# A change to a kernel

A Trainium2 kernel in Tile for eight cores. Each change is traced through the code before it is run; then its result is given, and at the end why.

## The inputs

From the reference program:

~~~python
D_MODEL = 2048
BATCH = 1
SEQ = 256
DEPTH = 2
N_MIXERS = 2
N_HEADS = 16
HEAD_DIM = D_MODEL // N_HEADS
Q_BLOCK = 128
CONV_WIDTH = 3
D_FF = 4 * D_MODEL
N_MOD = 6
RMS_EPS = 1e-6
FORGET_BIAS_CENTER = 3.0
kernel_name = 'fox_shortconv_hybrid_adaln'
_drawn_inputs = setup_float32
def setup_float32(seed: int = 0) -> dict:
    key = jax.random.key(0)
    ks = jax.random.split(key, 16)
    D = D_MODEL
    n_fox = (DEPTH + 1) // 2
    n_conv = DEPTH // 2
    nrm = lambda k, shape, fan_in, mult=1.0: jax.random.normal(k, shape, jnp.float32) * (mult * fan_in ** -0.5)
    return {
        'x': jax.random.normal(ks[0], (BATCH, SEQ, D), jnp.float32),
        'c': jax.random.normal(ks[1], (BATCH, D), jnp.float32),
        'ada_w': nrm(ks[2], (DEPTH, D, N_MOD * D), D, 0.5),
        'ada_b': 0.01 * jax.random.normal(ks[3], (DEPTH, N_MOD * D), jnp.float32),
        'norm_mix': 1.0 + 0.02 * jax.random.normal(ks[4], (DEPTH, D), jnp.float32),
        'norm_mlp': 1.0 + 0.02 * jax.random.normal(ks[5], (DEPTH, D), jnp.float32),
        'fox_w_in': nrm(ks[6], (n_fox, D, 3 * D + N_HEADS), D),
        'fox_b_f': FORGET_BIAS_CENTER + 0.1 * jax.random.normal(ks[7], (n_fox, N_HEADS), jnp.float32),
        'fox_w_out': nrm(ks[8], (n_fox, D, D), D),
        'conv_w_in': nrm(ks[9], (n_conv, D, 3 * D), D),
        'conv_w': nrm(ks[10], (n_conv, CONV_WIDTH, D), CONV_WIDTH),
        'conv_w_out': nrm(ks[11], (n_conv, D, D), D),
        'mlp_w_up': nrm(ks[12], (DEPTH, D, D_FF), D),
        'mlp_w_down': nrm(ks[13], (DEPTH, D_FF, D), D_FF),
        'final_norm': 1.0 + 0.02 * jax.random.normal(ks[14], (D,), jnp.float32),
    }
def setup_float32(seed=0):
    import zlib
    import numpy as np
    out = dict(_drawn_inputs(seed))
    spreads = {}
    factors = {'norm_mix': 4.547, 'norm_mlp': 4.27, 'fox_b_f': 64.0, 'final_norm': 7.657}
    for name, (base, spread) in spreads.items():
        noise = np.random.default_rng([zlib.crc32(name.encode()), seed]).standard_normal(out[name].shape)
        drawn = base * np.exp(spread * noise) if base else spread * noise
        out[name] = __import__('jax').numpy.asarray(drawn.astype(out[name].dtype))
    for name, factor in factors.items():
        out[name] = (out[name] * factor).astype(out[name].dtype)
    return out
def setup_inputs():
    return {k: jnp.asarray(v).astype(jnp.bfloat16) for k, v in setup_float32(0).items()}
~~~

## The kernel

This version passes the check below.

~~~python
from concourse import mybir
import concourse.bass as bass
from concourse.masks import make_identity
from concourse.libnrt import PhysicalAddress, logical_to_physical_core_id, get_dma_mask_from_physical
BF = mybir.dt.bfloat16
HF = mybir.dt.float16
F32 = mybir.dt.float32
U16 = mybir.dt.uint16
ALU = mybir.AluOpType
ACT = mybir.ActivationFunctionType
AX = mybir.AxisListType
GROUPS = [list(range(8))]
D = 2048
TH = 128
NH = 2
EPS = 1e-6
NEG = -1e30
RING = 16
DEPTH_Q = 4
FU = False
F0B = False
F1B = False
F2B = False
FY = False
def input_shard_spec():
    eight = ("core_a", "core_b", "hbm")
    return {
        "norm_mix": (None, eight),
        "norm_mlp": (None, eight),
        "final_norm": (eight,),
        "conv_w": (None, None, eight),
        "fox_w_out": (None, None, eight),
        "conv_w_out": (None, None, eight),
        "mlp_w_up": (None, None, eight),
        "mlp_w_down": (None, eight, None),
    }
class K:
    pass
def fused_send(tc, cc, sem, src_of, dst_of, then=None):
    same = True
    for arm in tc.SwitchCoreId([mybir.EngineType.Pool], n=256):
        me = arm.logical % 8
        base = arm.logical - me
        phys = [logical_to_physical_core_id(base + r, arm.node_id_4, trn_type="TRN2") for r in range(8)]
        mask = min(get_dma_mask_from_physical(arm.pa.phys, p) for p in phys)
        pas = [PhysicalAddress.from_phys(p) for p in phys]
        dst = [bass.Dst(dst_of(me), rid=pas[r].rid, pnc=pas[r].pnc, write_sem=sem.sem) for r in range(8)]
        if same:
            tr = [bass.RemoteDMATransfer(dma_engine_mask=mask, srcs=[src_of(0)], dsts=dst)]
        else:
            tr = [bass.RemoteDMATransfer(dma_engine_mask=mask, srcs=[src_of(r)], dsts=[dst[r]]) for r in range(8)]
        cc.remote_dma_fused(tr)
        if then is not None:
            then()
    return 64
def kernel(tc, ins, outs):
    nc = tc.nc
    out = outs[0]
    nc.scalar.preload_act_table_set("natural_log_exp_and_others")
    from contextlib import ExitStack
    with ExitStack() as es:
        cst = es.enter_context(tc.sbuf_pool(name="cst", bufs=1))
        ring = es.enter_context(tc.sbuf_pool(name="ring", bufs=RING))
        wk = es.enter_context(tc.sbuf_pool(name="wk", bufs=2))
        gp = es.enter_context(tc.sbuf_pool(name="gp", bufs=2))
        pmm = es.enter_context(tc.psum_pool(name="pmm", bufs=4))
        psm = es.enter_context(tc.psum_pool(name="psm", bufs=2))
        pat = es.enter_context(tc.psum_pool(name="pat", bufs=2))
        es.enter_context(tc.manual_schedule(engines={mybir.EngineType.PE, mybir.EngineType.DVE, mybir.EngineType.Activation}))
        def cols(ap2d, off, n):
            return ap2d[:, off:off + n].rearrange("(k p) f -> p k f", p=128)
        def dyn(ap2d, base, n=256):
            return ap2d[:, bass.ds(pid * n + base, n)].rearrange("(k p) f -> p k f", p=128)
        def ada_src(l, c):
            return dyn(ins["ada_w"][l], c * D)
        def up_src(l, j):
            return cols(ins["mlp_w_up"][l], 256 * j, 256)
        def down_src(l, j):
            return ins["mlp_w_down"][l][:, 512 * j:512 * j + 512].rearrange("(k p) f -> p k f", p=128)
        fw = ins["fox_w_in"][0]
        cw = ins["conv_w_in"][0]
        def make_plan(pid):
            A = lambda l, c: (("ada", l, c), ada_src(l, c))
            U = lambda l, j: (("up", l, j), up_src(l, j))
            Dn = lambda l, j: (("down", l, j), down_src(l, j))
            C = lambda i: (("conv", i), dyn(cw, i * D))
            F = lambda i: (("fox", i), dyn(fw, i * D))
            plan = [A(0, 0), A(0, 1), F(0), F(1), F(2), A(0, 2), A(0, 3), (("fox_out",), cols(ins["fox_w_out"][0], 0, 256)), A(0, 4)]
            plan += [U(0, j) for j in range(4)] + [A(0, 5)] + [Dn(0, j) for j in range(4)]
            plan += [A(1, 1), A(1, 0), C(1), C(2), C(0), A(1, 2), (("conv_out",), cols(ins["conv_w_out"][0], 0, 256)), A(1, 4), A(1, 3), (("g1x",), None)]
            plan += [U(1, j) for j in range(4)] + [A(1, 5)] + [Dn(1, j) for j in range(4)]
            return plan
        PRE = ["xt", "xn", "xnT", "hT"]
        state = K()
        state.next = 0
        state.done = 0
        W = {}
        dmas = []
        def throttle(inst, depth=DEPTH_Q):
            if len(dmas) >= depth:
                tc.add_manual_dep(inst.ins, dmas[-depth].ins.name,
                                  mybir.DependencyInfo(mybir.DependencyClass.Sync, mybir.DependencyReason.DATA),
                                  reason="bounded DMA queue")
            dmas.append(inst)
        def load_next():
            key, src = plan[state.next]
            state.next += 1
            if src is None:
                W[key] = ring.tile([128, 16, TH + 4], BF, name="g1x", tag="w")
                return
            kt, n = src.shape[1], src.shape[2]
            t = ring.tile([128, kt, n], BF, name="w", tag="w")
            step = kt // 4
            for i in range(4):
                throttle(nc.sync.dma_start(out=t[:, i * step:(i + 1) * step, :], in_=src[:, i * step:(i + 1) * step, :]),
                         3 if key == ("up", 0, 1) else DEPTH_Q)
            W[key] = t
        def pump():
            while state.next < len(plan) and state.next + len(PRE) < state.done + RING:
                load_next()
        used = set()
        def finish(key):
            used.add(key)
            order = PRE + [k for k, _ in plan]
            while state.done < len(order) and order[state.done] in used:
                state.done += 1
            pump()
        vec = cst.tile([48, 128], BF, name="vec")
        nc.vector.memset(vec[:], 0.0)
        ident_f = cst.tile([128, 128], F32, name="ident_f")
        make_identity(nc, ident_f[:])
        ident = cst.tile([128, 128], BF, name="ident")
        nc.vector.tensor_copy(ident[:], ident_f[:])
        ident_h = cst.tile([128, 128], HF, name="ident_h")
        nc.vector.tensor_copy(ident_h[:], ident_f[:])
        gpid = nc.gpsimd.partition_id()
        vpid = nc.vector.partition_id()
        tpid = nc.tensor.partition_id()
        cvec = cst.tile([16, 128], BF, name="cvec")
        xt = ring.tile([128, NH, D], BF, name="xt", tag="w")
        xn_t = ring.tile([128, NH, D], HF, name="xn", tag="w")
        xnT = ring.tile([128, 16, 256], HF, name="xnT", tag="w")
        hT = ring.tile([128, 16, 256], HF, name="hT", tag="w")
        xin = ins["x"][0]
        am = cst.tile([128, 40], BF, name="am")
        ag0 = cst.tile([128, 8, 40], BF, name="ag0")
        nc.sync.dma_start(out=cvec[:], in_=ins["c"].rearrange("o (k p) -> (o k) p", p=128))
        throttle(nc.sync.dma_start(out=xt[:, 0, :], in_=xin[0:TH, :]))
        pid = nc.sync.partition_id()
        plan = make_plan(pid)
        load_next()
        load_next()
        for i in range(2):
            throttle(nc.sync.dma_start(out=xt[:, 1, 1024 * i:1024 * i + 1024], in_=xin[TH:2 * TH, 1024 * i:1024 * i + 1024]))
        nc.gpsimd.dma_start(out=vec[24:28, :], in_=ins["norm_mix"].rearrange("l (b p) -> (l b) p", p=128))
        nc.gpsimd.dma_start(out=vec[28:32, :], in_=ins["norm_mlp"].rearrange("l (b p) -> (l b) p", p=128))
        nc.gpsimd.dma_start(out=vec[32:34, :], in_=ins["final_norm"].rearrange("(b p) -> b p", p=128))
        nc.gpsimd.dma_start(out=vec[34:40, :], in_=ins["conv_w"][0].rearrange("t (b p) -> (t b) p", p=128))
        for l in range(2):
            nc.gpsimd.dma_start(
                out=vec[12 * l:12 + 12 * l, :],
                in_=ins["ada_b"][l].rearrange("(c f) -> c f", f=D)[:, bass.ds(gpid * 256, 256)].rearrange("c (b p) -> c b p", p=128))
        NMIX, NMLP, NFIN, CONVW = 24, 28, 32, 34
        bft = cst.tile([128, 2], BF, name="bft")
        nc.gpsimd.dma_start(out=am[:, 8:40].rearrange("p (b f) -> p b f", b=2),
                            in_=fw[bass.ds(gpid * 256, 256), 3 * D:3 * D + 16].rearrange("(b p) f -> p b f", p=128))
        nc.gpsimd.dma_start(out=bft[:], in_=ins["fox_b_f"][:, bass.ds(gpid * 2, 2)].to_broadcast([128, 2]))
        load_next()
        load_next()
        load_next()
        pump()
        ones_f = cst.tile([128, 128], F32, name="ones_f")
        nc.vector.memset(ones_f[:], 1.0)
        ones_b = cst.tile([128, 1], BF, name="ones_b")
        nc.vector.memset(ones_b[:], 1.0)
        eps_t = cst.tile([128, 1], F32, name="eps_t")
        nc.vector.memset(eps_t[:], EPS)
        u0 = cst.tile([128, 256], BF, name="u0")
        nc.gpsimd.memset(u0[:], -1.0)
        nc.gpsimd.affine_select(out=u0[:], in_=u0[:], compare_op=ALU.is_ge, fill=0.0, base=0,
                                pattern=[[1, 256]], channel_multiplier=-1)
        u1 = cst.tile([128, 256], BF, name="u1")
        nc.gpsimd.memset(u1[:], -1.0)
        nc.gpsimd.affine_select(out=u1[:], in_=u1[:], compare_op=ALU.is_ge, fill=0.0, base=-128,
                                pattern=[[1, 256]], channel_multiplier=-1)
        mask_f = cst.tile([128, 128], F32, name="mask_f")
        nc.gpsimd.memset(mask_f[:], 0.0)
        nc.gpsimd.affine_select(out=mask_f[:], in_=mask_f[:], compare_op=ALU.is_ge, fill=NEG, base=0,
                                pattern=[[-1, 128]], channel_multiplier=1)
        mask = cst.tile([128, 128], BF, name="mask")
        nc.gpsimd.tensor_copy(mask[:], mask_f[:])
        cu = cst.tile([128, 2, 256 + 2], F32, name="cu")
        nc.gpsimd.memset(cu[:, :, 0:2], 0.0)
        cact = cst.tile([128, 16], HF, name="cact")
        def activate_c():
            pc = psm.tile([128, 16], BF, name="pc", tag="ps")
            nc.tensor.transpose(pc[:], cvec[:], ident[0:16, 0:16])
            cT = cst.tile([128, 16], F32, name="cT")
            nc.vector.tensor_copy(cT[:], pc[:])
            csg = cst.tile([128, 16], F32, name="csg")
            nc.scalar.activation(csg[:], cT[:], ACT.Exp, scale=-1.0)
            nc.vector.tensor_scalar(csg[:], csg[:], 1.0, None, op0=ALU.add)
            nc.vector.reciprocal(csg[:], csg[:])
            nc.vector.tensor_mul(cact[:], csg[:], cT[:])
        vT = cst.tile([128, 48], F32, name="vT")
        def vectors():
            pv = psm.tile([128, 48], BF, name="pv", tag="ps")
            nc.tensor.transpose(pv[:], vec[:], ident[0:48, 0:48])
            nc.vector.tensor_copy(vT[:], pv[:])
        mods = {}
        def warm(n, pool=None, tag="ps"):
            ps = (pool or psm).tile([128, 128], F32, name="warm", tag=tag)
            for i in range(n):
                nc.tensor.matmul(ps[:], ident[:], ident[:], start=True, stop=True)
        def ada(l, c, row=None, out=None):
            w = W[("ada", l, c)]
            ps = pmm.tile([128, 2], F32, name="pada", tag="mm") if (l, c) == (1, 5) else psm.tile([128, 2], F32, name="pada", tag="ps")
            for b in range(2):
                for k in range(16):
                    nc.tensor.matmul(ps[:, b:b + 1], w[:, k, b * 128:(b + 1) * 128], cact[:, k:k + 1],
                                     start=(k == 0), stop=(k == 15))
            m = cst.tile([128, 2], F32, name="mod%d%d" % (l, c)) if out is None else out
            if row is None or out is None:
                bias = vT[:, 12 * l + 2 * c:12 * l + 2 * c + 2] if row is None else bp1[:, row - NMIX:row - NMIX + 2]
                nc.vector.tensor_add(m[:, 0:2], ps[:], bias)
            else:
                for b in range(2):
                    nc.vector.tensor_scalar(m[:, b:b + 1], ps[:, b:b + 1], vT[:, row + b:row + b + 1],
                                            gb[:, row - NMIX + b:row - NMIX + b + 1], op0=ALU.mult, op1=ALU.add)
            mods[l, c] = m
            finish(("ada", l, c))
            return m if row is None else (m, row)
        gb = cst.tile([128, 2], F32, name="gb")
        bp1 = cst.tile([128, 8], F32, name="bp1")
        def gain_bias():
            for i, (l, c) in enumerate(((0, 1), (1, 1), (0, 4), (1, 4))):
                o = 12 * l + 2 * c
                nc.vector.tensor_scalar(bp1[:, 2 * i:2 * i + 2], vT[:, o:o + 2], 1.0, None, op0=ALU.add)
            nc.vector.tensor_mul(gb[:], bp1[:, 0:2], vT[:, NMIX:NMIX + 2])
        def exchange(dst, src, pattern, kind, h, fused=False):
            with tc.collective(replica_groups=GROUPS, shared_outs=[dst], sems=1, stream="h%d" % h) as cc:
                (r,) = cc.sems
                if fused and kind == "repeat":
                    if kind == "repeat":
                        inc = fused_send(tc, cc, r, lambda q: src, lambda me: dst[:, me])
                    else:
                        inc = fused_send(tc, cc, r, lambda q: src[:, q, :], lambda me: dst[:, me, :])
                else:
                    inc = cc.remote_dma_broadcast_einops(dst, src, remote_sem=r, **{kind: pattern})
                cc.wait_inc(r, inc, acquire=[dst])
        xinv = {}
        def xstats(h, part=None):
            if part == 1:
                nc.vector.tensor_scalar(xn_t[:, h, :], xt[:, h, :], xinv[h][:], None, op0=ALU.mult)
                return
            ssq = wk.tile([128, 1], F32, name="ssq")
            junk = gp.tile([128, D], BF, name="junk", tag="dsend")
            nc.scalar.activation(junk[:], xt[:, h, :], ACT.Square, accum_out=ssq[:])
            lnv = wk.tile([128, 1], F32, name="lnv")
            nc.scalar.activation(lnv[:], ssq[:], ACT.Ln, bias=eps_t[:], scale=1.0 / D)
            inv = wk.tile([128, 1], F32, name="inv")
            nc.scalar.activation(inv[:], lnv[:], ACT.Exp, scale=-0.5)
            xinv[h] = inv
            if part is None:
                xstats(h, 1)
        def xtrans(h):
            for g in range(2):
                pt = pmm.tile([128, 8, 128], HF, name="pt", tag="mm")
                for k in range(8):
                    nc.tensor.transpose(pt[:, k, :], xn_t[:, h, (8 * g + k) * 128:(8 * g + k + 1) * 128], ident_h[:])
                eng = nc.vector.tensor_copy if g == 0 else nc.scalar.copy
                eng(xnT[:, 8 * g:8 * g + 8, h * TH:(h + 1) * TH], pt[:])
        def hmod(h):
            ts = slice(h * TH, (h + 1) * TH)
            for k in range(16):
                r, b = divmod(k, 2)
                sc, sh0 = ag0[:, r, 2 * b:2 * b + 2].bitcast(F32), ag0[:, r, 4 + 2 * b:6 + 2 * b].bitcast(F32)
                if k % 4 == 3:
                    nc.gpsimd.tensor_scalar(hT[:, k, ts], xnT[:, k, ts], sc, sh0, op0=ALU.mult, op1=ALU.add)
                elif k % 2 == 0:
                    nc.vector.tensor_scalar(hT[:, k, ts], xnT[:, k, ts], sc, sh0, op0=ALU.mult, op1=ALU.add)
                else:
                    nc.scalar.activation(hT[:, k, ts], xnT[:, k, ts], ACT.Identity, scale=sc, bias=sh0)
        xres = [None, None]
        def residual():
            pr = pmm.tile([128, 2, 256], BF, name="pr", tag="mm")
            for h in range(NH):
                for b in range(2):
                    nc.tensor.transpose(pr[:, b, h * TH:(h + 1) * TH], xt[:, h, bass.ds(tpid * 256 + b * 128, 128)], ident[:])
            for h in range(NH):
                xres[h] = cst.tile([128, 2, TH], F32, name="xres0_%d" % h)
                nc.vector.tensor_copy(xres[h][:], pr[:, :, h * TH:(h + 1) * TH])
        qT = cst.tile([128, 2, 256], HF, name="qT", tag="qT")
        kT = cst.tile([128, 2, 256], HF, name="kT", tag="kT")
        vv = cst.tile([128, NH, 256], HF, name="vv", tag="vv")
        lfb = cst.tile([128, NH, 2, 2, 128], BF, name="lfb")
        def proj_qk(i, h, between=None):
            ts = slice(h * TH, (h + 1) * TH)
            w = W[("fox", i)]
            ps = pmm.tile([128, 2, TH], F32, name="pqk", tag="mm")
            for b in range(2):
                for k in range(16):
                    nc.tensor.matmul(ps[:, b, :], w[:, k, b * 128:(b + 1) * 128], hT[:, k, ts], start=(k == 0), stop=(k == 15))
                if b == 0 and between is not None:
                    between()
            if i == 0:
                nc.scalar.mul(qT[:, :, ts], ps[:], float(128 ** -0.5))
            else:
                nc.vector.tensor_copy(kT[:, :, ts], ps[:])
            if h == 1:
                finish(("fox", i))
        def proj_v(h):
            ts = slice(h * TH, (h + 1) * TH)
            w = W[("fox", 2)]
            ps = pmm.tile([128, 256], F32, name="pvv", tag="mm")
            for k in range(16):
                nc.tensor.matmul(ps[:], hT[:, k, ts], w[:, k, :], start=(k == 0), stop=(k == 15))
            nc.scalar.copy(vv[:, h, :], ps[:])
            if h == 1:
                finish("hT")
                finish(("fox", 2))
        def forget(h):
            ts = slice(h * TH, (h + 1) * TH)
            ps = psm.tile([128, 16], F32, name="pfg", tag="ps")
            for k in range(16):
                nc.tensor.matmul(ps[:], hT[:, k, ts], ag0[:, k // 2, 8 + 16 * (k % 2):24 + 16 * (k % 2)], start=(k == 0), stop=(k == 15))
            z = wk.tile([128, 2], F32, name="z")
            nc.vector.tensor_add(z[:], ps[:, bass.ds(vpid * 2, 2)], bft[:])
            az = wk.tile([128, 2], F32, name="az")
            nc.scalar.activation(az[:], z[:], ACT.Abs)
            nc.scalar.activation(az[:], az[:], ACT.Exp, scale=-1.0)
            nc.scalar.activation(az[:], az[:], ACT.Ln, bias=1.0)
            lf = wk.tile([128, 2], F32, name="lf")
            nc.vector.scalar_tensor_tensor(lf[:], z[:], 0.0, az[:], op0=ALU.min, op1=ALU.subtract)
            lw = lf[:].rearrange("p (b o) -> p b o", o=1).to_broadcast([128, 2, 128])
            nc.vector.tensor_copy(lfb[:, h, 0], lw)
            nc.vector.tensor_sub(lfb[:, h, 1], lw, lfb[:, h, 0])
        pn_, sc_ = {}, {}
        def scores(h):
            nk = (h + 1) * TH
            ts = slice(h * TH, (h + 1) * TH)
            sc_[h] = []
            for hd in range(2):
                s = pat.tile([128, 256], F32, name="psc", tag="pa")
                sc_[h].append(s)
                for e in range(2):
                    nc.tensor.matmul(s[:, 0:nk], lfb[:, 0, e, hd, :], u0[:, 0:nk], start=(e == 0), stop=False)
                    if h == 1:
                        nc.tensor.matmul(s[:, 0:nk], lfb[:, 1, e, hd, :], u1[:, 0:nk], start=False, stop=False)
                nc.tensor.matmul(s[:, ts], ident[:], mask[:], start=False, stop=False)
                nc.tensor.matmul(s[:, 0:nk], qT[:, hd, ts], kT[:, hd, 0:nk], start=False, stop=True)
        def softmax(h):
            nk = (h + 1) * TH
            mx = wk.tile([128, 2], F32, name="mx")
            pexp = wk.tile([128, 2, 256], HF, name="pexp")
            sm = wk.tile([128, 2], F32, name="sm")
            pn = wk.tile([128, 2, 256], HF, name="pn")
            for hd in range(2):
                s = sc_[h][hd]
                nc.vector.reduce_max(mx[:, hd:hd + 1], s[:, 0:nk], axis=AX.X)
                nc.vector.tensor_scalar(mx[:, hd:hd + 1], mx[:, hd:hd + 1], -1.0, None, op0=ALU.mult)
                nc.scalar.activation(pexp[:, hd, 0:nk], s[:, 0:nk], ACT.Exp, bias=mx[:, hd:hd + 1],
                                     accum_out=sm[:, hd:hd + 1])
            for hd in range(2):
                nc.vector.reciprocal(sm[:, hd:hd + 1], sm[:, hd:hd + 1])
                nc.vector.tensor_scalar(pn[:, hd, 0:nk], pexp[:, hd, 0:nk], sm[:, hd:hd + 1], None, op0=ALU.mult)
            pn_[h] = pn
        pTs_ = {}
        def ptrans(h):
            pn = pn_[h]
            pT = pat.tile([128, 2, 2, 128], HF, name="pTp", tag="pa")
            pTs = wk.tile([128, 2, 2, 128], HF, name="pTs")
            for hd in range(2):
                for kb in range(h + 1):
                    nc.tensor.transpose(pT[:, hd, kb, :], pn[:, hd, kb * TH:(kb + 1) * TH], ident_h[:])
            nc.vector.tensor_copy(pTs[:, :, 0:h + 1, :], pT[:, :, 0:h + 1, :])
            pTs_[h] = pTs
        def pv(h):
            pTs = pTs_[h]
            po = pat.tile([128, 2, TH], F32, name="po", tag="pa")
            for hd in range(2):
                for kb in range(h + 1):
                    nc.tensor.matmul(po[:, hd, :], vv[:, kb, hd * 128:(hd + 1) * 128], pTs[:, hd, kb, :],
                                     start=(kb == 0), stop=(kb == h))
            o = gp.tile([128, 2, TH], HF, name="osend", tag="osend")
            nc.vector.tensor_copy(o[:], po[:])
            return o
        sq_, ss_ = {}, {}
        def sumsq(h):
            ps = psm.tile([128, 1], F32, name="pss", tag="ps")
            for b in range(2):
                nc.tensor.matmul(ps[:], sq_[h][:, b, :], ones_b[:], start=(b == 0), stop=(b == 1))
            ss_[h] = ps
        msg_ = {}
        def mnew(h):
            msg_[h] = gp.tile([128, 2, TH + 4], BF, name="msg", tag="msg")
        def mshift(h, sh):
            nc.vector.tensor_copy(msg_[h][:, :, TH + 2:TH + 4], sh[:].rearrange("p (b o) -> p b o", o=1).to_broadcast([128, 2, 2]))
        def mscale(h, a, bs=(0, 1)):
            am_, row = a
            for b in bs:
                nc.vector.tensor_scalar(msg_[h][:, b, 2:TH + 2], xres[h][:, b, :], am_[:, b:b + 1], vT[:, row + b:row + b + 1],
                                        op0=ALU.mult, op1=ALU.mult)
        def residual_step(h, name, tag, gate, a, product):
            xn = cst.tile([128, 2, TH], F32, name=name, tag=tag)
            sq = wk.tile([128, 2, TH], BF, name="sq", tag="sq")
            old, xres[h], sq_[h] = xres[h], xn, sq
            for b in range(2):
                ps = pmm.tile([128, TH], F32, name="pres", tag="mm")
                product(b, ps)
                nc.vector.scalar_tensor_tensor(xn[:, b, :], ps[:], gate[:, b:b + 1], old[:, b, :], op0=ALU.mult, op1=ALU.add)
                nc.scalar.activation(sq[:, b, :], xn[:, b, :], ACT.Square)
                if a is not None:
                    mscale(h, a, (b,))
        def mfill(h):
            m = msg_[h]
            nc.vector.tensor_copy(m[:, :, 0:2].bitcast(F32), ss_[h][:].rearrange("p (b o) -> p b o", o=1).to_broadcast([128, 2, 1]))
            return m[:]
        def msend(h, fused=False):
            m = mfill(h)
            g = gp.tile([128, 16, TH + 4], BF, name="g%d" % h, tag="g")
            exchange(g[:].bitcast(U16).rearrange("p (r b) t -> p r b t", b=2), m.bitcast(U16), "R p b t -> S p R b t", "repeat", h, fused)
            return g
        def msg_tiles():
            gs = [gp.tile([128, 16, TH + 4], BF, name="g%d" % h, tag="g") for h in range(NH)]
            return gs, [g[:].bitcast(U16).rearrange("p (r b) t -> p r b t", b=2) for g in gs]
        def msg_in(cc, sem, h, gu):
            return cc.remote_dma_broadcast_einops(gu[h], mfill(h).bitcast(U16), remote_sem=sem, repeat="R p b t -> S p R b t")
        def inv_of(ssum):
            lnv = wk.tile([128, 1], F32, name="lnv2")
            n = ssum.shape[0]
            nc.scalar.activation(lnv[0:n], ssum, ACT.Ln, bias=eps_t[0:n], scale=1.0 / D)
            inv = wk.tile([128, 1], F32, name="inv2", tag="inv3", bufs=3)
            nc.scalar.activation(inv[0:n], lnv[0:n], ACT.Exp, scale=-0.5)
            return inv
        def token_inv(g):
            ss = wk.tile([128, 1], F32, name="ss")
            part = g[:].rearrange("p (r b) t -> p r b t", b=2)[:, :, 0, 0:2].bitcast(F32)
            nc.vector.reduce_sum(ss[:], part, axis=AX.XY)
            return inv_of(ss[:])
        def diag_inv(g, mid=None):
            inv = token_inv(g)
            if mid is not None:
                mid()
            dg = wk.tile([128, 128], F32, name="dg")
            nc.vector.tensor_scalar(dg[:], ident_f[:], inv[:], None, op0=ALU.mult)
            return dg
        def inv_bcast(dg, pool=None, tag="ps"):
            ps = (pool or psm).tile([128, 128], F32, name="pib", tag=tag)
            nc.tensor.matmul(ps[:], ones_f[:], dg[:], start=True, stop=True)
            ib = wk.tile([128, 128], F32, name="ib")
            nc.scalar.copy(ib[:], ps[:])
            return ib
        def mixer_out(key, src, gate, h, l, a=None):
            w = W[key]
            def product(b, ps):
                for k in range(16):
                    nc.tensor.matmul(ps[:], w[:, k, b * 128:(b + 1) * 128], src[:, k // 2, k % 2, :], start=(k == 0), stop=(k == 15))
            residual_step(h, "xmid%d_%d" % (l, h), "xmid%d" % h, gate, a, product)
            if h == 1:
                finish(key)
        def proj_mm(key, g, last, between=None):
            w = W[key]
            ps = []
            for b in range(2):
                ps.append(pmm.tile([128, TH + 1], F32, name="pup", tag="mm"))
                for k in range(16):
                    nc.tensor.matmul(ps[b][:], w[:, k, b * 128:(b + 1) * 128], g[:, k, 2:TH + 3],
                                     start=(k == 0), stop=(k == 15))
                if b == 0 and between is not None:
                    between()
            if last:
                finish(key)
            return ps
        def times_inv(ps, ib, name, then):
            t = wk.tile([128, 2, TH], F32, name=name)
            for b in range(2):
                nc.vector.tensor_mul(t[:, b, :], ps[b][:, 0:TH], ib[:])
                then(b, t[:, b, :], ps[b][:, TH:TH + 1])
        def up_evac(ps, ib, u, j):
            t2 = wk.tile([128, 2, TH], F32, name="t2")
            times_inv(ps, ib, "t1", lambda b, t, c: nc.vector.tensor_scalar(t2[:, b, :], t, c, 0.0, op0=ALU.add, op1=ALU.max))
            nc.scalar.activation(u[:, 2 * j:2 * j + 2, :], t2[:], ACT.Square)
        def down(l, h, j, u, s, last, t0=0, tn=TH, gates=None):
            w = W[("down", l, j)]
            for q in range(2):
                k0 = 4 * j + 2 * q
                if gates is None:
                    ps = pmm.tile([128, 2, TH], F32, name="pdn", tag="mm")
                for b in range(2):
                    po = pmm.tile([128, TH], F32, name="pdg", tag="mm") if gates is not None else ps[:, b, :]
                    for k in range(8):
                        nc.tensor.matmul(po[:, 0:tn], w[:, k, (2 * q + b) * 128:(2 * q + b + 1) * 128], u[:, k, t0:t0 + tn],
                                         start=(k == 0), stop=(k == 7))
                    if gates is None:
                        continue
                    gt = gates[:, k0 + b:k0 + b + 1]
                    if b == 0:
                        nc.scalar.activation(s[:, k0 + b, 0:tn], po[:, 0:tn], ACT.Copy, scale=gt)
                    else:
                        nc.vector.tensor_scalar(s[:, k0 + b, 0:tn], po[:, 0:tn], gt, None, op0=ALU.mult)
                if gates is None:
                    (nc.scalar.copy, nc.vector.tensor_copy)[q](s[:, k0:k0 + 2, 0:tn], ps[:, :, 0:tn])
            if last:
                finish(("down", l, j))
        def dsend(s, h, fused):
            rg = gp.tile([128, 8, 256], BF, name="rg%d" % h, tag="ex", bufs=4)
            exchange(rg[:], s[:].rearrange("p (r b) t -> p r (b t)", b=2), "R p S f -> S p R f", "rearrange", h, fused)
            return rg
        def reduce(l, h, rg, gate, a=None):
            def product(b, ps):
                for r in range(8):
                    nc.tensor.matmul(ps[:], ident[:], rg[:, r, b * TH:(b + 1) * TH], start=(r == 0), stop=(r == 7))
            residual_step(h, "xend%d_%d" % (l, h), "xend%d" % h, gate, a, product)
        cst_ = {}
        def conv_c(h, ps, ib):
            z = wk.tile([128, 2, TH], F32, name="czc")
            times_inv(ps, ib, "t1", lambda b, t, c: nc.vector.tensor_scalar(z[:, b, :], t, c, None, op0=ALU.add))
            cst_["z"] = z
        def conv_u(h, ps, ib):
            z = cst_["z"]
            o0 = h * TH
            times_inv(ps, ib, "t1", lambda b, t, c: nc.vector.scalar_tensor_tensor(
                cu[:, b, 2 + o0:2 + o0 + TH], t, c, z[:, b, :], op0=ALU.add, op1=ALU.mult))
            cst_["acc"] = wk.tile([128, 2, TH], F32, name="acc")
        def conv_taps(h):
            o0 = h * TH
            acc = cst_["acc"]
            for b in range(2):
                nc.scalar.activation(acc[:, b, :], cu[:, b, o0:o0 + TH], ACT.Copy, scale=vT[:, CONVW + b:CONVW + 1 + b])
            for t_ in (1, 2):
                for b in range(2):
                    nc.vector.scalar_tensor_tensor(acc[:, b, :], cu[:, b, o0 + t_:o0 + t_ + TH],
                                                   vT[:, CONVW + 2 * t_ + b:CONVW + 2 * t_ + b + 1],
                                                   acc[:, b, :], op0=ALU.mult, op1=ALU.add)
        def conv_b(h, ps, ib):
            y = gp.tile([128, 2, TH], BF, name="ysend", tag="osend")
            acc = cst_["acc"]
            t = wk.tile([128, 2, TH], F32, name="t1")
            for b in range(2):
                nc.vector.tensor_mul(t[:, b, :], ps[b][:, 0:TH], ib[:])
            for b in range(2):
                nc.vector.scalar_tensor_tensor(y[:, b, :], t[:, b, :], ps[b][:, TH:TH + 1], acc[:, b, :], op0=ALU.add, op1=ALU.mult)
            return y
        def ysend(h, y, fused):
            yg = gp.tile([128, 8, 2, TH], BF, name="yg%d" % h, tag="ex", bufs=4)
            exchange(yg[:], y[:], "R p b t -> S p R b t", "repeat", h, fused)
            return yg
        frow = cst.tile([128, 256], F32, name="frow")
        def row_diag(v):
            dgs = []
            for b in range(2):
                dgs.append(wk.tile([128, 128], F32, name="dgr", tag="dg"))
                nc.vector.tensor_scalar(dgs[b][:], ident_f[:], v[:, b:b + 1], None, op0=ALU.mult)
            return dgs
        def row_of(dgs):
            ps = pmm.tile([128, 2, 128], F32, name="prow", tag="mm")
            for b in range(2):
                nc.tensor.matmul(ps[:, b, :], ones_f[:], dgs[b][:], start=True, stop=True)
            return ps
        hl_ = {}
        def split_x(h):
            t = cst.tile([128, 2, 2, TH], BF, name="hl%d" % h, tag=("qT", "kT")[h])
            nc.vector.tensor_copy(t[:, 0], xres[h][:])
            nc.vector.tensor_sub(t[:, 1], xres[h][:], t[:, 0])
            hl_[h] = t
        acc_ = {}
        def start_acc(i, h, t0, tn):
            pool, tag = ((pat, "pa"), (psm, "ps"), (pmm, "mm"))[i]
            acc_[i] = [pool.tile([128, 128], F32, name="plr%d" % i, tag=tag) for _ in range(2)]
            for b in range(2):
                for e in range(2):
                    nc.tensor.matmul(acc_[i][b][0:tn, :], hl_[h][:, e, b, t0:t0 + tn], ident[:], start=(e == 0), stop=False)
        def last_reduce(rg, i, tn, wait):
            pss = acc_[i]
            wait()
            m = gp.tile([128, 256], BF, name="fmsg", tag="fmsg", bufs=3)
            ss = wk.tile([128, 2], F32, name="fss", bufs=3)
            for b in range(2):
                ps = pss[b]
                for r in range(8):
                    nc.tensor.matmul(ps[0:tn, :], rg[:, r, b, :], ident[:], start=False, stop=(r == 7))
                sq = wk.tile([128, 128], BF, name="fsq", tag="sq")
                nc.scalar.activation(sq[0:tn], ps[0:tn], ACT.Square, accum_out=ss[0:tn, b:b + 1])
                nc.vector.tensor_mul(m[0:tn, 128 * b:128 * b + 128], ps[0:tn], frow[0:tn, 128 * b:128 * b + 128])
            return m, ss
        def final_inv(tn, sg):
            ss = wk.tile([128, 1], F32, name="ssf", bufs=3)
            nc.vector.reduce_sum(ss[0:tn], sg[0:tn], axis=AX.XY)
            return inv_of(ss[0:tn])
        def final(row0, tn, g, cuts, split, inv):
            ot = ring.tile([128, 8, 256], BF, name="ot", tag="w")
            for q, (r0, r1) in enumerate(cuts):
                if q == 0 or r1 < 8:
                    nc.vector.tensor_scalar(ot[0:tn, r0:r1], g[0:tn, r0:r1, 0:256], inv[0:tn], None, op0=ALU.mult)
                else:
                    nc.scalar.activation(ot[0:tn, r0:r1], g[0:tn, r0:r1, 0:256], ACT.Copy, scale=inv[0:tn])
            for r0, r1 in (cuts if split else ((0, 8),)):
                nc.sync.dma_start(out=out[0, row0:row0 + tn, 256 * r0:256 * r1],
                                  in_=ot[0:tn, r0:r1].rearrange("p r f -> p (r f)"))
        activate_c()
        xstats(0)
        xtrans(0)
        vectors()
        gain_bias()
        ada(0, 0, None, am[:, 4:8].bitcast(F32))
        ada(0, 1, NMIX, am[:, 0:4].bitcast(F32))
        exchange(ag0[:].bitcast(U16), am[:].bitcast(U16), "R p f -> S p R f", "repeat", 0)
        warm(28)
        xstats(1, 0)
        hmod(0)
        xstats(1, 1)
        def second_half():
            xtrans(1)
            finish("xn")
            hmod(1)
            finish("xnT")
        def pv0():
            o = pv(0)
            late.append(fused_send(tc, cc, sems[2], lambda q: o[:], lambda me: og0[:, me]))
        late = []
        gs, gu = msg_tiles()
        og0, og1 = [gp.tile([128, 8, 2, TH], HF, name="og%d" % h, tag="ex", bufs=4) for h in range(NH)]
        cc_es = ExitStack()
        cc = cc_es.enter_context(tc.collective(replica_groups=GROUPS, shared_outs=gu + [og0[:], og1[:]], sems=4, stream="h1"))
        sems = list(cc.sems)
        proj_qk(0, 0, second_half)
        proj_qk(1, 0)
        forget(0)
        forget(1)
        residual()
        finish("xt")
        proj_qk(0, 1)
        scores(0)
        softmax(0)
        proj_v(0)
        ada(0, 2)
        ptrans(0)
        proj_qk(1, 1, pv0)
        scores(1)
        softmax(1)
        proj_v(1)
        ptrans(1)
        sh = ada(0, 3)
        o1 = pv(1)
        mnew(0)
        mshift(0, sh)
        cc.wait_inc(sems[2], late.pop(), acquire=[og0[:]])
        mixer_out(("fox_out",), og0, mods[0, 2], 0, 0)
        a = ada(0, 4, NMLP)
        mscale(0, a)
        sumsq(0)
        m0 = mfill(0).bitcast(U16)
        c0 = []
        cy = fused_send(tc, cc, sems[3], lambda q: o1[:], lambda me: og1[:, me],
                        lambda: c0.append(cc.remote_dma_broadcast_einops(gu[0], m0, remote_sem=sems[0], repeat="R p b t -> S p R b t")))
        c0 = c0[0]
        warm(24)
        mnew(1)
        mshift(1, sh)
        dgs = row_diag(vT[:, NFIN:NFIN + 2])
        cc.wait_inc(sems[3], cy, acquire=[og1[:]])
        mixer_out(("fox_out",), og1, mods[0, 2], 1, 0, a)
        prow = row_of(dgs)
        sumsq(1)
        c1 = msg_in(cc, sems[1], 1, gu)
        nc.vector.tensor_copy(frow[:], prow[:].rearrange("p b t -> p (b t)"))
        class MLP:
            def __init__(self, l):
                self.l = l
                self.us = [wk.tile([128, 8, TH], BF, name="u", tag="u") for _ in range(2)]
                self.ds = [gp.tile([128, 16, TH], BF, name="dsend", tag="dsend") for _ in range(2)]
                self.ib = [None, None]
            def up(self, h, j, g, last, between=None, mid=None, fill=None):
                if j == 0 and between is None:
                    dg = diag_inv(g)
                ps = proj_mm(("up", self.l, j), g, last, between)
                if j == 0 and between is not None:
                    dg = diag_inv(g, mid)
                if fill is not None:
                    fill()
                if j == 0:
                    self.ib[h] = inv_bcast(dg, *((pmm, "mm") if self.l else ()))
                up_evac(ps, self.ib[h], self.us[h], j)
            def down(self, h, j, last):
                down(self.l, h, j, self.us[h], self.ds[h], last)
            def send(self, h):
                return dsend(self.ds[h], h, False)
        M = MLP(0)
        g0, g1 = gs
        cc.wait_inc(sems[0], c0, acquire=[gu[0]])
        M.up(0, 0, g0, False)
        M.up(0, 1, g0, False)
        cc.wait_inc(sems[1], c1, acquire=[gu[1]])
        cc_es.close()
        M.up(1, 0, g1, True)
        M.up(1, 1, g1, True)
        for j in (2, 3):
            M.up(0, j, g0, False)
            M.up(1, j, g1, True)
        ada(0, 5)
        for j in range(4):
            M.down(0, j, False)
        rg0 = M.send(0)
        M.down(1, 0, True)
        M.down(1, 1, True)
        gs, gu = msg_tiles()
        g0, g1 = gs
        rg1 = gp.tile([128, 8, 256], BF, name="rg1", tag="ex", bufs=4)
        yg0 = gp.tile([128, 8, 2, TH], BF, name="yg0", tag="ex", bufs=4)
        with tc.collective(replica_groups=GROUPS, shared_outs=[gu[0], rg1[:], gu[1], yg0[:]], sems=4, stream="h1") as cc:
            sems = list(cc.sems)
            reduce(0, 0, rg0, mods[0, 5])
            a = ada(1, 1, NMIX + 2)
            mnew(0)
            mscale(0, a)
            sumsq(0)
            sh = ada(1, 0)
            mshift(0, sh)
            c0 = msg_in(cc, sems[0], 0, gu)
            M.down(1, 2, True)
            M.down(1, 3, True)
            cr = cc.remote_dma_broadcast_einops(rg1[:], M.ds[1][:].rearrange("p (r b) t -> p r (b t)", b=2),
                                                remote_sem=sems[1], rearrange="R p S f -> S p R f")
            cc.wait_inc(sems[0], c0, acquire=[gu[0]])
            dg0 = diag_inv(g0)
            ps = proj_mm(("conv", 1), g0, False)
            ib0 = inv_bcast(dg0)
            conv_c(0, ps, ib0)
            ps = proj_mm(("conv", 2), g0, False)
            conv_u(0, ps, ib0)
            cc.wait_inc(sems[1], cr, acquire=[rg1[:]])
            mnew(1)
            mshift(1, sh)
            reduce(0, 1, rg1, mods[0, 5], a)
            late = []
            def msg1():
                sumsq(1)
                late.append(msg_in(cc, sems[2], 1, gu))
            msg1()
            ps = proj_mm(("conv", 0), g0, False)
            conv_taps(0)
            yA = conv_b(0, ps, ib0)
            cy = fused_send(tc, cc, sems[3], lambda q: yA[:], lambda me: yg0[:, me])
            cc.wait_inc(sems[2], late.pop(), acquire=[gu[1]])
            cc.wait_inc(sems[3], cy, acquire=[yg0[:]])
        cg1 = g1
        g0 = gp.tile([128, 16, TH + 4], BF, name="g0", tag="g")
        g1 = W[("g1x",)]
        gu = [g[:].bitcast(U16).rearrange("p (r b) t -> p r b t", b=2) for g in (g0, g1)]
        yg1 = gp.tile([128, 8, 2, TH], BF, name="yg1", tag="ex", bufs=4)
        with tc.collective(replica_groups=GROUPS, shared_outs=[yg1[:]] + gu, sems=3, stream="h0") as cc:
            sems = list(cc.sems)
            warm(16)
            dg1 = diag_inv(cg1)
            ps = proj_mm(("conv", 1), cg1, True)
            ib1 = inv_bcast(dg1)
            conv_c(1, ps, ib1)
            ps = proj_mm(("conv", 2), cg1, True)
            conv_u(1, ps, ib1)
            conv_taps(1)
            ps = proj_mm(("conv", 0), cg1, True)
            yB = conv_b(1, ps, ib1)
            ada(1, 2)
            a = ada(1, 4, NMLP + 2)
            mnew(0)
            mixer_out(("conv_out",), yg0, mods[1, 2], 0, 1, a)
            split_x(0)
            sh = ada(1, 3)
            sumsq(0)
            m0 = mfill(0).bitcast(U16)
            mshift(0, sh)
            c0 = []
            def message():
                c0.append(sum(cc.remote_dma_broadcast_einops(gu[0][:, :, :, w], m0[:, :, w], remote_sem=sems[1],
                                                             repeat="R p b t -> S p R b t")
                              for w in (slice(0, TH + 2), slice(TH + 2, TH + 4))))
            cy = fused_send(tc, cc, sems[0], lambda q: yB[:], lambda me: yg1[:, me], message)
            c0 = c0[0]
            M = MLP(1)
            start_acc(0, 0, 0, TH)
            warm(9, pmm, "mm")
            mnew(1)
            mshift(1, sh)
            cc.wait_inc(sems[0], cy, acquire=[yg1[:]])
            mixer_out(("conv_out",), yg1, mods[1, 2], 1, 1, a)
            late = []
            def msg1():
                sumsq(1)
                late.append(msg_in(cc, sems[2], 1, gu))
            cc.wait_inc(sems[1], c0, acquire=[gu[0]])
            M.up(0, 0, g0, False, msg1, lambda: split_x(1), lambda: start_acc(1, 1, 0, 64))
            M.up(0, 1, g0, False)
            cc.wait_inc(sems[2], late.pop(), acquire=[gu[1]])
        M.up(1, 0, g1, True)
        M.up(1, 1, g1, True)
        M.up(0, 2, g0, False)
        M.up(1, 2, g1, True)
        M.up(0, 3, g0, False)
        ada(1, 5)
        gall = cst.tile([128, 8, 2], F32, name="gall")
        exchange(gall[:], mods[1, 5][:], "R p f -> S p R f", "repeat", 0)
        gates = gall[:].rearrange("p r b -> p (r b)")
        M.up(1, 3, g1, True)
        finish(("g1x",))
        both = M.ds[1][:].rearrange("p k t -> p (k t)").rearrange("p (i k t) -> p i k t", i=2, k=16)
        parts = [(0, 0, TH, M.ds[0][:]), (1, 0, 64, both[:, 0]), (1, 64, 64, both[:, 1])]
        rgs = [gp.tile([128, 8, 2, tn], BF, name="rgt%d" % i, tag="ex", bufs=4) for i, (_, _, tn, _) in enumerate(parts)]
        fgs = [ring.tile([128, 8, 256], BF, name="fg%d" % i, tag="w") for i in range(3)]
        sgs = [cst.tile([128, 8, 2], F32, name="sg%d" % i) for i in range(3)]
        outs_ = []
        for i, (_, _, tn, _) in enumerate(parts):
            outs_ += [rgs[i][:].rearrange("p r b t -> p r (b t)"), fgs[i][0:tn].bitcast(U16), sgs[i][0:tn]]
        with tc.collective(replica_groups=GROUPS, shared_outs=outs_, sems=6, stream="h0") as cc:
            incs = {}
            def tail_send(i):
                s_ = parts[i][3]
                incs[i] = cc.remote_dma_broadcast_einops(outs_[3 * i], s_.rearrange("p (r b) t -> p r (b t)", b=2),
                                                         remote_sem=cc.sems[2 * i], rearrange="R p S f -> S p R f")
            def tail_reduce(i):
                _, _, tn, _ = parts[i]
                m, ss = last_reduce(rgs[i], i, tn, lambda: cc.wait_inc(cc.sems[2 * i], incs[i], acquire=[outs_[3 * i]]))
                incs[3 + i] = cc.remote_dma_broadcast_einops(outs_[3 * i + 1], m[0:tn].bitcast(U16),
                                                             remote_sem=cc.sems[2 * i + 1], repeat="R p f -> S p R f")
                incs[3 + i] += cc.remote_dma_broadcast_einops(outs_[3 * i + 2], ss[0:tn], remote_sem=cc.sems[2 * i + 1],
                                                              repeat="R p f -> S p R f")
            def tail_inv(i):
                cc.wait_inc(cc.sems[2 * i + 1], incs[3 + i], acquire=outs_[3 * i + 1:3 * i + 3])
                return final_inv(parts[i][2], sgs[i])
            def tail_final(i, row0, cuts, split, inv):
                final(row0, parts[i][2], fgs[i], cuts, split, inv)
            for j in range(2):
                down(1, 0, j, M.us[0], parts[0][3], False, gates=gates)
                for i in (1, 2):
                    down(1, 1, j, M.us[1], parts[i][3], i == 2, 64 * i - 64, 64, gates)
            for j in (2, 3):
                down(1, 0, j, M.us[0], parts[0][3], False, gates=gates)
            tail_send(0)
            for i, j in ((1, 2), (2, 2), (1, 3)):
                down(1, 1, j, M.us[1], parts[i][3], i == 2, 64 * i - 64, 64, gates)
            tail_send(1)
            down(1, 1, 3, M.us[1], parts[2][3], True, 64, 64, gates)
            tail_send(2)
            tail_reduce(0)
            start_acc(2, 1, 64, 64)
            tail_reduce(1)
            tail_reduce(2)
            i0 = tail_inv(0)
            i1 = tail_inv(1)
            tail_final(0, 0, ((0, 3), (3, 6), (6, 8)), True, i0)
            i2 = tail_inv(2)
            tail_final(1, TH, ((0, 8),), False, i1)
            tail_final(2, TH + 64, ((0, 6), (6, 8)), False, i2)
~~~

## The check

Each version is built for the chip and then run in the instruction-level simulator with its race detector on. The run must end, and the outputs must be finite and agree with the reference within bounds. A version can fail by a data race, a semaphore race, a deadlock, NaN or inf, wrong values, a read of memory that it has not written, or a refusal by the build. The simulator fills memory that was never written with NaN and refuses most reads of bytes that still belong to an earlier tile. Tile gives a tile its slot at its first write; tiles of one tag take their slots in the order in which the code first writes them, while other ready work may be reordered; a deadlock over slots is found when the kernel is built. The race detector takes semaphore waits and drains, with what follows from them, as order. Queue order serves between TensorE's matmuls and transposes, except in the row-tile case below; on another engine it does not order a compute instruction's write after an earlier compute instruction's read, whatever the distance. It also counts as data races, when nothing orders them, two engines on one PSUM bank and 32-partition quadrant, reads included; two matmuls from different row tiles of one tiling mode into one bank and quadrant; and two Pool instructions in which different Q7 cores both read or both write the same 16 partitions, the cores being counted from each operand's start partition. A wait on an engine's compute instruction covers its earlier compute instructions. Most reads of SBUF or PSUM bytes last written under another tensor's name are refused, padding included.

## Change 1, to the kernel above

~~~diff
--- before.py
+++ after.py
@@ -655,16 +655,17 @@
         cy = fused_send(tc, cc, sems[3], lambda q: o1[:], lambda me: og1[:, me],
                         lambda: c0.append(cc.remote_dma_broadcast_einops(gu[0], m0, remote_sem=sems[0], repeat="R p b t -> S p R b t")))
         c0 = c0[0]
-        warm(24)
+        warm(14)
         mnew(1)
         mshift(1, sh)
-        dgs = row_diag(vT[:, NFIN:NFIN + 2])
+        prow = row_of(row_diag(vT[:, NFIN:NFIN + 2]))
+        nc.vector.tensor_copy(frow[:], prow[:].rearrange("p b t -> p (b t)"))
         cc.wait_inc(sems[3], cy, acquire=[og1[:]])
         mixer_out(("fox_out",), og1, mods[0, 2], 1, 0, a)
-        prow = row_of(dgs)
-        sumsq(1)
-        c1 = msg_in(cc, sems[1], 1, gu)
-        nc.vector.tensor_copy(frow[:], prow[:].rearrange("p b t -> p (b t)"))
+        late = []
+        def msg1():
+            sumsq(1)
+            late.append(msg_in(cc, sems[1], 1, gu))
         class MLP:
             def __init__(self, l):
                 self.l = l
@@ -689,9 +690,9 @@
         M = MLP(0)
         g0, g1 = gs
         cc.wait_inc(sems[0], c0, acquire=[gu[0]])
-        M.up(0, 0, g0, False)
+        M.up(0, 0, g0, False, msg1)
         M.up(0, 1, g0, False)
-        cc.wait_inc(sems[1], c1, acquire=[gu[1]])
+        cc.wait_inc(sems[1], late.pop(), acquire=[gu[1]])
         cc_es.close()
         M.up(1, 0, g1, True)
         M.up(1, 1, g1, True)
~~~

### Trace

**Step 1. The hunks.**
- `warm(24)` becomes `warm(14)`: ten fewer matmuls into one `psm` tile, tag "ps".
- `row_of(row_diag(...))` and the copy into `frow` move ahead of the wait on `sems[3]`. They touch `wk` tag "dg", one `pmm` tile "prow" (tag "mm") and the constant `frow`.
- `sumsq(1)` and `msg_in(cc, sems[1], 1, gu)` move into a closure `msg1`, whose count goes into a new list `late`. They touch `psm` tag "ps", `msg_[1]`, `sems[1]` and `gu[1]`.
- `M.up(0, 0, g0, False, msg1)` passes the closure as `between`. The wait on `sems[1]` takes its count from `late.pop()`.

**Step 2. `warm(14)`.** Each trip writes `ps[:]` with `start=True, stop=True`, and nothing reads the tile. The count carries no data. Its slot turns over in "ps" as before, one tile for the call.

**Step 3. `row_diag` and `row_of`, moved up.** Are their inputs written? `vT` is written whole by `vectors()` early on, and columns 32 and 33 come from `vec[32:34]`, loaded from `final_norm`. `ident_f` and `ones_f` are constants set at the start.

`row_diag` writes two "dgr" tiles under tag "dg" (2 slots). The next "dg" tile is the one in `diag_inv(g0)`. It takes the first of those slots once the first `row_of` matmul has read it, and that matmul is now earlier on the PE queue than before.

`row_of` runs for b=0 and b=1 on columns 0–127 and 128–255 of one 1 KiB tile. The Trainium skill's PSUM page says a `first_mm` clears the bits of the whole bank but leaves the data. Neither half accumulates after the other starts, so b=0's result stands.

**Step 4. The "mm" slots around prow.** `pmm` has 4 slots. The tiles in order are the two "pres" of `mixer_out` for half 0, then prow, then the two "pres" of half 1, then the "pup" tiles. The first two "pres" are read by DVE and released before `mshift(1, sh)`, with the instructions of half 0. prow is read by one DVE copy, issued directly after `row_diag`.

Can DVE and PE wait on each other here? DVE runs `mshift`, two diagonal writes, then the `frow` copy. PE runs 14 warm matmuls, then two matmuls that wait for the diagonals. The copy waits for those matmuls. None of this needs og1, so the chain ends. Earlier DVE work (`mfill(0)`) is already ahead, so message 0 is not held by the copy.

**Step 5. `frow` itself.** Its only readers are the `tensor_mul` lines in `last_reduce`, at the tail. The write still comes first under the same name, on the same [128, 256] F32 shape. The PSUM source is one operand into SBUF, which DVE may read.

**Step 6. Names.** `late` was used by `pv0`, run inside `proj_qk(1, 1, pv0)`, and emptied by the first `late.pop()` at the wait on `sems[2]`. Rebinding it afterwards leaves nothing behind. Later code rebinds `late` and `msg1` again, but only after this `late.pop()` has run. `c1` and `dgs` have no other readers in the printed code. `prow` has none beyond its copy.

**Step 7. What `M.up(0, 0, g0, False, msg1)` runs.** With `between` set and j=0, the first `diag_inv` is skipped. `proj_mm` then writes 16 matmuls for b=0, calls `msg1`, and writes 16 more for b=1. Then `dg = diag_inv(g, mid)` runs with `mid=None`, which the function tests. `fill` is None. `inv_bcast(dg, *())` uses psm because `self.l` is 0. So `self.ib[0]` is set before `up_evac`, and the second call with j=1 finds it.

**Step 8. Does message 1 still get good data?** `sumsq(1)` reads `sq_[1]`, written in `mixer_out(og1)`. Tag "sq" has 2 slots; the tiles for halves 0 and 1 fill them, and the next "sq" tile comes only in `reduce`, after. `msg_[1]` gets columns 2–129 from `mscale` inside `residual_step`, 130–131 from `mshift`, and 0–1 from `mfill(1)`. All 132 columns of both blocks are written before the send reads them.

**Step 9. Slots of "ps" (2).** In order: pada (0,4), pss for half 0, warm, pss for half 1, pib. The pss of half 0 is released by `mfill(0)`, and warm by its own last matmul. pss(1) is read by `mfill(1)` on DVE. pib is written after `diag_inv`, and takes the slot that warm had. No tile waits for a reader placed behind it.

**Step 10. A cycle across engines?** PE: pup b=0 waits on g0, then `sumsq(1)`, pup b=1, then pib, which waits on dg. DVE: `mfill(1)` waits on pss(1), then `reduce_sum`, later dg. ACT: the squares of half 1, then Ln and Exp for `token_inv`, then the ib copy. Each wait points backward in the listed order. "pup" holds two of four "mm" slots until `up_evac`; the second `M.up(0, 1)` takes two more, which the released prow and "pres" tiles leave free.

**Step 11. A cycle across cores?** Every core now issues message 1 after waiting for all eight message 0s. Message 0 is issued in the `then` of `fused_send`, before the `sems[3]` wait, and depends on `m0` only. So no core's message 0 waits for any message 1. The wait on `sems[1]` stands after both the send and `M.up(0, 1)`, in program order on every core, and before `cc_es.close()`.

**Step 12. Semaphore mixing.** `sems[0]` counts message 0 only, `sems[1]` message 1 only, `sems[3]` og1 and `sems[2]` og0. Can a faster core's message 1 satisfy the wait on `sems[0]`? It raises a different semaphore, so no. The count popped from `late` is the same einops return value as `c1` was.

**Step 13. Early reads of `g1`.** The first reader is `M.up(1, 0, g1, True)`, after the `acquire=[gu[1]]`. Between the send and that wait only `g0` is read. The remote writes into `g1` land in the other "g" slot.

**Step 14. PSUM overlap of engines.** DVE reads pss(1) while PE goes on with pup b=1 in a `pmm` bank; these are different tiles and so different banks. The prow copy runs beside later "pres" writes in other slots.

**Step 15. Weight ring.** `finish(("fox_out",))` is still in the half-1 `mixer_out`, and "up" keys finish in the same places, so the prefetch order is unaltered.

**Step 16. Weighing.** No fault was found. The riskiest new access is message 1's send in the middle of the first up projection, paired with the later wait. `late.append(msg_in(cc, sems[1], 1, gu))` runs before `cc.wait_inc(sems[1], late.pop(), acquire=[gu[1]])`, and that closes it. The forecast is that the version should pass.

Verdict before the run: it passes the check (chance of passing: 92 in 100).

### Result

The version passed the check.

## Why change 1 passed

A near version deadlocked:

~~~text
concourse.bass_interp.DeadlockException: Deadlock detected!
Tile dg_1886 (needed by I-1887, InstTensorScalarPtr from kernel.py::446) is waiting for a slot of tag 'dg' (without tag= or offset=, a tile's tag is its name) of pool 'wk' (bufs=2); all of that tag's slots are held by dgr_1779, dgr_1781.
Tile w_1987 (needed by I-1988, InstDMACopy from kernel.py::115) is waiting for a slot of tag 'w' (without tag= or offset=, a tile's tag is its name) of pool 'ring' (bufs=16); all of that tag's slots are held by w_1066, w_1071, w_1076, w_1081, w_1086, w_1091, w_1096, w_1143, w_1826, w_1831, w_202, w_207, w_212, w_593, w_598, w_603.
[cut]
~~~

From that version to this one:

~~~diff
--- before.py
+++ after.py
@@ -656,8 +656,9 @@
                         lambda: c0.append(cc.remote_dma_broadcast_einops(gu[0], m0, remote_sem=sems[0], repeat="R p b t -> S p R b t")))
         c0 = c0[0]
-        warm(24)
+        warm(14)
         mnew(1)
         mshift(1, sh)
-        dgs = row_diag(vT[:, NFIN:NFIN + 2])
+        prow = row_of(row_diag(vT[:, NFIN:NFIN + 2]))
+        nc.vector.tensor_copy(frow[:], prow[:].rearrange("p b t -> p (b t)"))
         cc.wait_inc(sems[3], cy, acquire=[og1[:]])
         mixer_out(("fox_out",), og1, mods[0, 2], 1, 0, a)
@@ -692,6 +693,4 @@
         M.up(0, 0, g0, False, msg1)
         M.up(0, 1, g0, False)
-        prow = row_of(dgs)
-        nc.vector.tensor_copy(frow[:], prow[:].rearrange("p b t -> p (b t)"))
         cc.wait_inc(sems[1], late.pop(), acquire=[gu[1]])
         cc_es.close()
~~~

The place most easily broken is tag "dg" of pool `wk`, with `bufs=2`. `row_diag` fills both slots with its "dgr" tiles, and `diag_inv`, inside `M.up(0, 0, g0, False, msg1)`, asks for the next one. A slot comes free only after the `row_of` matmul that reads it.

`prow = row_of(row_diag(vT[:, NFIN:NFIN + 2]))` puts those matmuls ahead of the up projection. They need only `vT`, `ident_f`, `ones_f` and a "mm" slot.

The near version kept `dgs = row_diag(...)` early and ran `prow = row_of(dgs)` after `M.up(0, 1, g0, False)`. PE is under `manual_schedule`, so `row_of` stood behind the `inv_bcast` matmul, which reads `dg`. That `dg` needed a slot which only `row_of` could free: a cycle.

The message names it: `dg_1886` waits while `dgr_1779` and `dgr_1781` hold all of tag 'dg'. The stalled ring tile `w_1987` is likely a consequence. The slot rule comes from the message and the statement of the check, the order from the code. In the kernel before the change, `row_of(dgs)` also stood before `M.up(0, 0, g0, False)`.

The new send closes as well: `late.pop()` follows the call that runs `msg1`, on the same `sems[1]`.

On a chip. No chip run of this version is shown, and a pass in the simulator leaves that open.

The trace in hindsight. The forecast was right. Step 3 decided it: it names the two "dg" slots, the `diag_inv(g0)` tile that follows, and the `row_of` matmul that frees a slot earlier on PE. Step 16 ranks the message 1 send as riskiest, although the near run broke at "dg". Steps 1 and 3 count `row_diag` among the moved work, but it already stood before the wait on `sems[3]`; only `row_of` and the copy into `frow` moved up.

Step 11 is false in "depends on `m0` only": `then()` runs after `cc.remote_dma_fused(tr)` in the same arm, so message 0 also stands behind the `o1` send. The conclusion survives, since `o1` needs no message. In the same step, message 1 follows message 0 through PE order behind matmuls that read `g0`; `wait_inc` itself holds no engine.

The pass settles steps 4, 9 and 10 on slot cycles, when the kernel is built, and step 11 on cycles across cores, in the simulator.

To carry over. When work is moved past a call that takes a tile of a shared tag, count that tag's slots and check that the reader freeing the slot which the new tile is to take stands, on its manually scheduled queue, before any instruction of that queue that depends on the new tile.
